# A change to a kernel

A Trainium2 kernel in raw Bass. Each change is traced through the code before it is run; then its result is given, and at the end why.

## The inputs

From the reference program:

~~~python
D_MODEL = 1024
BATCH = 1
SEQ = 256
DEPTH = 1
M_HEADS = 4
M_HEAD_DIM = 128
M_WIDTH = M_HEADS * M_HEAD_DIM
M_CONV = 4
M_CHUNK = 64
A_HEADS = 8
A_HEAD_DIM = 64
A_WIDTH = A_HEADS * A_HEAD_DIM
MOBA_BLOCK = 256
MOBA_TOPK = 3
Q_BLOCK = 64
ROPE_THETA = 10000.0
D_FF = ((8 * D_MODEL + 3 * 256 - 1) // (3 * 256)) * 256
N_MOD = 6
IN_SPLITS = (M_WIDTH, M_WIDTH, M_WIDTH, M_WIDTH, M_HEADS, M_HEADS, A_WIDTH, A_WIDTH, A_WIDTH, D_MODEL, D_MODEL)
D_IN = 4 * M_WIDTH + 2 * M_HEADS + 3 * A_WIDTH + 2 * D_MODEL
F_GATE_OFFSET = 4 * M_WIDTH + M_HEADS
RMS_EPS = 1e-6
POOL_WINDOWS = (2, 4, 8, 16)
N_POOL_GROUPS = len(POOL_WINDOWS)
POOL_GROUP_DIM = D_MODEL // 8
POOL_WIDTH = N_POOL_GROUPS * POOL_GROUP_DIM
SSD_WIDTH = D_MODEL
SSD_HEAD_DIM = 64
SSD_HEADS = SSD_WIDTH // SSD_HEAD_DIM
SSD_GROUPS = 2
HEADS_PER_GROUP = SSD_HEADS // SSD_GROUPS
SSD_STATE = 128
SSD_CONV = 4
SSD_CHUNK = 128
CONV_DIM = SSD_WIDTH + 2 * SSD_GROUPS * SSD_STATE
PEER_HEADS = 8
D_KEY = 256
def setup_inputs(seed=0):
    out = dict(first_inputs(seed))
    for name, value in second_inputs(seed + 1).items():
        if name != "x":
            out[name + "_2"] = value
    return out
def setup_inputs(seed=0):
    import zlib
    import numpy as np
    out = dict(_drawn_inputs(seed))
    spreads = {}
    factors = {'ada_b': 2.704,
     'norm1_g': 8.0,
     'norm2_g': 7.099,
     'conv_b': 64.0,
     'm_norm_g': 8.0,
     'norm_mix_2': 6.003,
     'norm_ffn_2': 22.064,
     'pool_b_2': 8.0,
     'pool_scale_2': 3.61,
     'conv_b_2': 21.836,
     'd_skip_2': 200.0,
     'ssd_norm_2': 36.118,
     'norm_final_2': 25.711}
    for name, (base, spread) in spreads.items():
        noise = np.random.default_rng([zlib.crc32(name.encode()), seed]).standard_normal(out[name].shape)
        drawn = base * np.exp(spread * noise) if base else spread * noise
        out[name] = jnp.asarray(drawn.astype(out[name].dtype))
    for name, factor in factors.items():
        out[name] = (out[name] * factor).astype(out[name].dtype)
    return out
~~~

## The kernel

This version passes the check below. Parts that the changes do not touch are left out, as marked.

~~~python
from contextlib import ExitStack, contextmanager
import concourse.bass as bass
from concourse import mybir
F32 = mybir.dt.float32
F32R = mybir.dt.float32r
F16 = mybir.dt.float16
I32 = mybir.dt.int32
U32 = mybir.dt.uint32
ALU = mybir.AluOpType
ACT = mybir.ActivationFunctionType
AX = mybir.AxisListType
P = 128
T = 256
NT = T // P
D = 1024
KC = D // P
MH, MD = 4, 128
# ... lines 18 to 40 left out
for _name, _width in (
    ("ada_b", 48), ("norm1", 8), ("norm2", 8), ("normf", 8), ("b_feat", Z_N), ("conv_w", 32), ("conv_b", 8),
    ("m_norm", 4), ("ada_b2", 48), ("norm_mix", 8), ("norm_ffn", 8), ("norm_final", 8), ("pool_b", 4),
    ("pool_scale", 4), ("conv_w2", 48), ("conv_b2", 12), ("d_skip", 8), ("ssd_norm", 8), ("b_i", 1), ("b_f", 1),
    ("dt_bias", 1), ("a_log", 1), ("inv_freq", 32),
):
    COLS[_name] = (sum(w for _, w in COLS.values()), _width)
NCOLS = sum(w for _, w in COLS.values())
STREAM = (("tok", 16), ("gates", 1), ("feat", 28), ("proj", 8), ("wout", 8), ("gateup", 44), ("down", 22),
          ("dt", 1), ("win2", 24), ("wout2", 12), ("query", 16), ("expert_down", 128), ("expert_up", 128))
UNITS = sum(n for _, n in STREAM)
SLOTS = 4
# ... lines 53 to 63 stand in the diff
MIX_FIRST = 152
GROUP = 4
GATE_BANKS = 3
GATE_SCALE = 2.0 ** 15
IOTA_BANK = 3
def starts(stages):
    at, n = {}, 0
    for name, count in stages:
# ... lines 72 to 91 left out
    before = {c: c.n for c in per}
# ... lines 93 to 101 left out
        self.eng, self.sem, self.count = eng, sem, Count()
# ... lines 103 to 106 left out
class Fill:
    def __init__(self, pe, psum, ready, drained):
        self.pe, self.psum, self.ready, self.drained, self.count = pe, psum, ready, drained, Count()
    def bank(self):
        n = self.count.n
        self.count.n += 1
        assert n >= BANKS or self.count.loop is None
        if n >= BANKS:
            self.pe.wait_ge(self.drained, self.count.value(BANKS))
        return self.psum[:, n % BANKS, :]
    def full(self, ins):
        ins.then_inc(self.ready, 1)
class Empty:
    def __init__(self, eng, psum, ready, drained):
        self.eng, self.psum, self.ready, self.drained, self.count = eng, psum, ready, drained, Count()
    def bank(self):
# ... lines 123 to 125 left out
        return self.psum[:, n % BANKS, :]
# ... lines 127 to 130 left out
def two_mixers_program(nc, x, c, c_2, pos, cols_in, bias_tok, pool_w, keys, ada, ada2, gates, tok, feat, proj,
                       wout, gateup, down, dt, win2, wout2, query, expert_down, expert_up, out):
    with ExitStack() as ctx:
        def sb(name, shape, dt=F32):
            return ctx.enter_context(nc.sbuf_tensor(name, shape, dt))
        sems = {}
        def sem(name):
            if name not in sems:
                sems[name] = ctx.enter_context(nc.semaphore(name))
            return sems[name]
        psA = ctx.enter_context(nc.psum_tensor("psA", [P, BANKS, 512], F32))
        psD = ctx.enter_context(nc.psum_tensor("psD", [P, BANKS, 512], F32))
# ... lines 143 to 147 left out
        RAW, HI, LO, X_AT, M_AT, H_AT, ARENA = 0, 4096, 6144, 8192, 10240, 12288, 16384
        raw = at_place("raw", RAW, SLOTS * 1024)
        w_hi = at_place("w_hi", HI, SLOTS * HALF, F32R)
        w_lo = at_place("w_lo", LO, SLOTS * HALF, F32R)
        xT = at_place("xT", X_AT, KC * T)[:, :].rearrange("p (k t) -> p k t", t=T)
        mT = at_place("mT", M_AT, KC * T)[:, :].rearrange("p (k t) -> p k t", t=T)
# ... lines 154 to 157 left out
        ident = sb("ident", [P, P])
        ones = sb("ones", [P, P])
# ... lines 160 to 162 left out
        mods = sb("mods", [P, 2, 48])
        scale_cols = sb("scale_cols", [P, 2, KC])
        eps = sb("eps", [P, 1])
# ... lines 166 to 235 left out
        after = ADA_SLOTS * D + 2 * D
# ... lines 237 to 270 left out
        u_hi, u_lo = [at_place(n, M_AT + k * 1024, 1024, F32R)[:, :].rearrange("p (k t) -> p k t", t=T)
                      for k, n in enumerate(("u_hi", "u_lo"))]
        U = arena[:, :].rearrange("p (e t) -> p e t", t=T)
# ... lines 274 to 286 left out
        roots = part(small, 224, 2, NT)
        inverses = part(small, 228, 2, NT)
# ... lines 289 to 320 left out
        pick_ps = psD[:, IOTA_BANK, 0:T].rearrange("p (a k) -> p a k", k=TOPK)
        iota_ps = psD[:, IOTA_BANK, T:T + NK]
        def col(name, j=0, n=1, parts=P):
            a, w = COLS[name]
            assert j + n <= w
            return cols[0:parts, a + j:a + j + n]
        def sel(h, heads):
            return ident[0:heads, h:h + 1].broadcast_to([heads, P])
# ... lines 329 to 336 left out
        def _(sp):
# ... lines 338 to 341 left out
            for z in range(2):
                sp.dma_start(xT[:, 4 * z:4 * z + 4, :], x[:, 4 * z:4 * z + 4, :]).then_inc(sem(f"x_in{z}"), 16)
            units, adas = Count(), Count()
            def load(src, width=1024):
                n = units.n
                units.n += 1
                if n >= 2 * SLOTS:
                    v = 2 * (n - (SLOTS if n >= 3 * SLOTS else 2 * SLOTS)) + 2
                    sp.wait_ge(lo_ready, v if units.loop is None else units.loop * 2 + v)
                own_place = SLOTS <= n < 2 * SLOTS
                dst = (raw_first if own_place else raw)[:, n % SLOTS * 1024:(n % SLOTS + 1) * 1024]
                if width < 1024:
                    dst = dst.rearrange("p (a n) -> p a n", n=width)
                sp.dma_start(dst, src).then_inc((raw_first_full if own_place else raw_full)[n % SLOTS], 16)
# ... lines 356 to 361 left out
            def stream(src, n, beside=None):
                turns, rest = divmod(n, 4)
                with repeat(sp, turns, {units: 4, adas: 4} if beside else {units: 4}) as i:
                    for j in range(4):
                        load(src(i * 4 + j))
                        if beside:
                            load_ada(beside(i * 4 + j))
                for j in range(turns * 4, n):
                    load(src(j))
            tok_chunks = tok.rearrange("(b q) p n -> p b q n", b=TOK_BLOCKS)
            for kc in range(KC):
                load_ada(ada[kc])
                load_ada(ada[KC + kc])
                load(tok_chunks[:, 0:2, kc // 2, kc % 2 * 512:kc % 2 * 512 + 512], 512)
                if kc % 2 == 0:
                    load(tok[8 + kc // 2])
            for q in range(4):
                load(tok[12 + q])
                if q >= 1:
                    load_ada(ada[adas.n])
            load(gates[0])
            ada_behind = (4, 5, 6, 7, 13, 14, 16, 17, 18, 19, 22, 23, 24, 25, 26)
            for u in range(Z_N):
                load(feat[u])
                if u in ada_behind:
                    load_ada(ada[adas.n])
                if u == 12:
                    sp.dma_start(c_row[:, 1, :], c_2.broadcast_to([P, D])).then_inc(sem("c_in"), 16)
            for u in range(8):
                load(proj[u])
                if u in (5, 7):
                    load_ada(ada[adas.n])
            for u in range(8):
                load(wout[u])
                if u in (0, 1, 5, 6):
                    load_ada(ada[adas.n])
            for u in range(4):
                load(gateup[u])
            for i in range(5):
                for j in range(8):
                    load(gateup[i * 8 + (j + 4)])
# ... lines 403 to 406 left out
            stream(lambda u: down[u], 8, lambda u: ada[u + 40])
            stream(lambda u: down[u + 8], 8, lambda u: ada2[u + 30])
            for j in range(6):
                load(down[16 + j])
                if j < 2:
                    load_ada(ada2[38 + j])
            load(dt[0])
            stream(lambda u: win2[u], XBC)
            for j in range(NPOOL):
                load(win2[XBC + KC + j])
            sp.wait_ge(d_drained, D_AT["down"] + 4)
            sp.dma_start(pool_wt, pool_w[:, :, :]).then_inc(sem("pool_w_in"), 16)
            sp.dma_start(keysT, keys[:, :, :]).then_inc(sem("keys_in"), 16)
            stream(lambda u: win2[u + XBC], KC)
            stream(lambda u: wout2[u], 12)
            for u in range(16):
                load(query[u])
# ... lines 424 to 430 stand in the diff
            sp.wait_ge(sem("out_stored"), 16 * (KC // 2))
        @block.gpsimd
        def _(pool):
            own = Own(pool, sem("pool_own"))
            own(nc.gpsimd.memset(ident[:, :], 0.0))
            own(nc.gpsimd.affine_select(out=ident[:, :], in_=ident[:, :], compare_op=ALU.not_equal, fill=1.0,
                                        base=0, pattern=[[-1, P]], channel_multiplier=1))
            own(nc.gpsimd.memset(mask_ts[:, :], 0.0))
# ... lines 439 to 443 left out
            nc.gpsimd.memset(ones[:, :], 1.0).then_inc(sem("consts"), 1)
            halves = Count()
            def lower_weights(n_units):
                for _ in range(2 * n_units):
                    n = halves.n
                    halves.n += 1
                    pool.wait_ge(hi_ready, halves.value())
                    s = n % SLOTS
                    nc.gpsimd.tensor_tensor(w_lo[:, s * HALF:(s + 1) * HALF], raw_half(n),
                                            w_hi[:, s * HALF:(s + 1) * HALF].bitcast(F32),
                                            ALU.subtract).then_inc(lo_ready, 1)
# ... lines 455 to 459 left out
            for first, n in ((0, DVE_FIRST), (DVE_LAST, MIX_FIRST + 2 - DVE_LAST),
                             (MIX_FIRST + 2, UNITS - DVE_LOWERS - MIX_FIRST - 2)):
                halves.n = 2 * first
                if first == MIX_FIRST + 2:
                    sum_heads()
                elif first:
                    pool.wait_ge(lo_ready, halves.n)
                peeled = n % 4 if first else n % 4 + 2 * SLOTS
# ... lines 468 to 473 stand in the diff
            own = Own(act, sem("act_own"))
            def silu_c(k):
                act.wait_ge(sem("c_in"), 16 * (k + 1))
                nc.scalar.activation(c_row[:, k, :], c_row[:, k, :], ACT.Silu).then_inc(sem("c_act"), 1)
            act.wait_ge(sem("c_in"), 16)
            nc.scalar.activation(c_one, c_one, ACT.Silu).then_inc(sem("c_one"), 1)
            act.wait_ge(sem("bias_in"), 16)
            rows = slice(0, TOK_BLOCKS)
# ... lines 482 to 486 left out
            def split_half():
# ... lines 488 to 496 left out
                nc.scalar.copy(w_hi[:, n % SLOTS * HALF:(n % SLOTS + 1) * HALF], raw_half(n)).then_inc(hi_ready, 1)
            def split(n_units=1):
                for _ in range(2 * n_units):
                    split_half()
            def table_of_roots():
                nc.scalar.activation(one_root, eps[:, 0:1], ACT.Sqrt)
            def square(src, sq, j, n, ready, signal):
                act.wait_ge(*ready)
                nc.scalar.activation(sq[:, j:j + n, :], src[:, j:j + n, :], ACT.Square,
                                     scale=D ** -0.5).then_inc(sem(signal), 1)
            def squares(src, sq, ready, signal="sq_ready"):
                for k in range(KC // 2):
                    square(src, sq, 2 * k, 2, ready(k), signal)
            def roots_of(name):
                if name == "ssq_both":
                    A.count.n += 1
                    act.wait_ge(a_ready, A_AT[name] + 1)
                    b = psA[:, A_AT[name] % BANKS, :]
                    sums = b[:, 0:2 * NT].rearrange("p (t c) -> p c t", c=2)
                    nc.scalar.activation(roots[:, 0, :], sums[:, 0, :], ACT.Sqrt,
                                         bias=eps[:, 0:1]).then_inc(sem("x_roots"), 1)
                    nc.scalar.activation(roots[:, 1, :], sums[:, 1, :], ACT.Sqrt,
                                         bias=eps_both).then_inc(sem("roots"), 1)
                else:
                    A.free(nc.scalar.activation(rms[:, :], A.bank()[:, 0:T], ACT.Sqrt, bias=eps[:, 0:1]))
            def norm_modulated(name, sq, shifts, ready=None, split_behind=None):
                if ready:
                    squares(xT[:, :, :], sq, ready)
                roots_of(name)
                for j in range(KC):
                    norm_modulated.n += 1
                    act.wait_ge(sem("xn_ready"), norm_modulated.n)
                    nc.scalar.activation(h_hi[:, j, :], sq[:, j, :], ACT.Identity, bias=shifts[:, j:j + 1],
                                         scale=1.0).then_inc(sem("h_hi"), 1)
# ... lines 531 to 534 left out
            for k in range(KC // 2):
                act.wait_ge(sem(f"x_in{k // 2}"), 16)
                nc.scalar.activation(xn[:, 2 * k:2 * k + 2, :], xT[:, 2 * k:2 * k + 2, :], ACT.Square,
                                     scale=D ** -0.5).then_inc(sem("x_squares"), 1)
            table_of_roots()
# ... lines 540 to 544 left out
            nc.scalar.activation(rms[:, :], psD[:, D_AT["ssq1"] % BANKS, 0:T], ACT.Sqrt,
                                 bias=eps[:, 0:1]).then_inc(d_drained, 1)
            def first_h(j):
                act.wait_ge(ada_used, 2 * j + 2)
                nc.scalar.activation(scale_cols[:, 0, j:j + 1], mods[:, 0, KC + j:KC + j + 1], ACT.Identity,
                                     bias=scale_b[:, j:j + 1], scale=col("norm1", j))
                own(nc.scalar.activation(mods[:, 0, j:j + 1], mods[:, 0, j:j + 1], ACT.Identity,
                                         bias=col("ada_b", j), scale=1.0))
                act.wait_ge(sem("x_inverted"), j + 1)
                own(nc.scalar.activation(xn[:, j, :], xn[:, j, :], ACT.Identity, bias=mods[:, 0, j:j + 1],
                                         scale=scale_cols[:, 0, j:j + 1]))
                nc.scalar.copy(h_hi[:, j, :], xn[:, j, :]).then_inc(sem("h_hi"), 1)
            act.wait_ge(sem("scale_b"), 1)
            for j in range(0, KC, 2):
                split(1)
                first_h(j)
                split(1)
                first_h(j + 1)
                split(1)
# ... lines 564 to 570 left out
            def log1p_exp(k, between=None):
                n = MH if k == 0 else SH
                act.wait_ge(sem("row_abs"), k + 1)
                nc.scalar.activation(r_e[0:n, :], r_abs[0:n, :], ACT.Exp, scale=-1.0).then_inc(sem("row_exp"), 1)
# ... lines 575 to 585 left out
            def qk_bias(j):
# ... lines 587 to 590 left out
                nc.scalar.activation(b[:, T:2 * T], b[:, 0:T], ACT.Identity,
                                     bias=col("b_feat", j)).then_inc(sem("qk_biased"), 1)
# ... lines 593 to 597 left out
            def m_silu(first):
                for j in range(first, first + 4):
                    act.wait_ge(d_drained, D_AT["qk"] + j + 1)
                    nc.scalar.activation(convT[:, j, :], convT[:, j, :], ACT.Silu,
                                         bias=col("conv_b", j)).then_inc(sem("m_qk"), 1)
            def softmax_exp(first):
                if first == 0:
                    act.wait_ge(sem("m_rows"), 1)
                    nc.scalar.activation(r_e[0:MH, :], r_t[0:MH, :], ACT.Exp, scale=-1.0).then_inc(sem("exp_m"), 1)
# ... lines 607 to 613 left out
            def m_decay_exp(first):
                act.wait_ge(sem("m_cols"), 1)
                for h in range(first, first + 2):
                    act.wait_ge(sem("m_args"), h + 1)
                    for t in range(NT):
                        a = mw[:, h, 0:T] if t == 0 else mw[:, h, T:3 * P]
                        nc.scalar.activation(a, a, ACT.Exp, bias=m_cols[:, 0, h, t:t + 1]).then_inc(sem("m_w"), 1)
# ... lines 621 to 623 left out
            def m_root():
                act.wait_ge(sem("m_ms"), 1)
                nc.scalar.activation(m_stat[:, 3, :], m_stat[:, 2, :], ACT.Sqrt,
                                     scale=1.0 / MD).then_inc(sem("m_rms"), 1)
# ... lines 628 to 638 left out
            for u in range(8, Z_N):
                split_half()
                A.free(nc.scalar.activation(zT[:, u, :], A.bank()[:, 0:T], ACT.Identity,
                                            bias=col("b_feat", u)))
# ... lines 643 to 659 left out
            def upper_m(j):
                act.wait_ge(d_drained, D_AT["proj"] + 2 * j + 2)
                nc.scalar.copy(h_hi[:, j, :], mT[:, j, :]).then_inc(sem("m_hi"), 1)
# ... lines 663 to 669 left out
            for j in range(KC):
                if j < KC - 1:
                    split(1)
                square(xT[:, :, :], xn, j, 1, (d_drained, D_AT["wout"] + j + 1), "x_squared")
# ... lines 674 to 692 left out
            nc.scalar.copy(ident_r, ident[:, :]).then_inc(sem("decay_consts"), 1)
# ... lines 694 to 701 left out
            squares(xT[:, :, :], xn2, lambda k: (d_drained, D_AT["down"] + k + 1))
# ... lines 703 to 707 left out
            nc.scalar.activation(a_col[0:SH, 0:1], col("a_log", parts=SH), ACT.Exp).then_inc(sem("a_exp"), 1)
            log1p_exp(1, split_half)
            def xbc_silu(j):
                act.wait_ge(d_drained, D_AT["xbc"] + j + 1)
                nc.scalar.activation(xbcT[:, j, :], xbcT[:, j, :], ACT.Silu,
                                     bias=col("conv_b2", j)).then_inc(sem("xbc"), 1)
# ... lines 714 to 718 left out
            for at, n in ((0, 0), (T, P)):
                nc.scalar.copy(u_rows[0:SH, at:at + T - n], r_u[0:SH, n:T]).then_inc(sem("u_upper"), 1)
# ... lines 721 to 731 left out
            for j in range(KC):
                split(1)
# ... lines 734 to 738 left out
            for h in range(SH):
# ... lines 740 to 742 left out
                nc.scalar.activation(ssd_w[:, h % 4, 0:T], b[:, 0:T], ACT.Exp, bias=s_cols[:, 0, 0, h:h + 1])
                A.free(nc.scalar.activation(ssd_w[:, h % 4, T:3 * P], b[:, T:3 * P], ACT.Exp,
                                            bias=s_cols[:, 0, 1, h:h + 1]))
# ... lines 746 to 749 left out
            table_of_roots()
            squares(mixT[:, NPOOL:MIXC, :], xn2, lambda k: (d_drained, D_AT["ssd"] + 2 * k + 2), "y_squares")
            split(1)
            A.count.n += 1
            nc.scalar.activation(rms[:, :], A.bank()[:, 0:T], ACT.Sqrt, bias=eps[:, 0:1]).then_inc(sem("y_roots"), 1)
            split(1)
            for j in range(NPOOL, MIXC):
                act.wait_ge(sem("ssd_normed"), j - NPOOL + 1)
                upper_mix(j)
                if j in (5, 7, 9):
                    split(1)
            split(6)
            squares(xT[:, :, :], xn2, lambda k: (d_drained, D_AT["wout2"] + k + 1))
            split(1)
            norm_modulated("ssq_ffn", xn2, mods[:, 1, 3 * KC:4 * KC])
            next_stage()
            for j in range(2 * QH):
                split(1)
# ... lines 768 to 773 left out
            def activate(dst):
                split(1)
                A.free(nc.scalar.activation(dst, A.bank()[:, 0:T], ACT.Gelu))
            with repeat(act, EARLY // 4, {A.count: 4, halves: 8}) as i:
                for j in range(4):
                    activate(U[:, i * 4 + j, :])
                    nc.scalar.copy(U[:, i * 4 + (j + P - LATE), :], ones[:, :].unsqueeze(1).broadcast_to([P, 2, P]))
            with repeat(act, 2, {A.count: 4, halves: 8}) as i:
                for j in range(4):
                    activate(U[:, i * 4 + (j + EARLY), :])
            act.wait_ge(sem("gate_args"), 1)
            nc.scalar.activation(late[:, 0:T], picked[:, 2, :], ACT.Exp, scale=-1.0).then_inc(sem("gate_exp"), 1)
# ... lines 786 to 788 left out
            def lower_hots(t):
                n = hots.n
                hots.n += 1
                for j in range(GROUP):
                    at = (GROUP + 1) * n + j + 2
                    act.wait_ge(sem("one_hots"), at if hots.loop is None else hots.loop * (GROUP + 1) + at)
                    nc.scalar.activation(hot_lo[:, n % GROUPS, j, :], hot[:, n % GROUPS, 1, j, :],
                                         ACT.Copy, scale=picksT[:, 3, bass.ds(t + j, 1)]).then_inc(sem("hot_lo"), 1)
            ones_n = Count()
            for j in range(EARLY + 8, P - LATE):
                activate(U[:, j, :])
                if j >= P - LATE - 2:
                    lower_hots((j - (P - LATE - 2)) * GROUP)
                if P - LATE - 6 <= j < P - LATE - 2:
                    if j == P - LATE - 6:
                        act.wait_ge(sem("picked"), 1)
                    for _ in range(2):
                        e = P - LATE + EARLY + 2 * ones_n.n
                        ones_n.n += 1
                        nc.scalar.copy(arena[:, e * T:(e + 2) * T],
                                       ones[:, :].unsqueeze(1).broadcast_to([P, 4, P])).then_inc(sem("last_ones"), 1)
            def activate_late(last=False):
                if not last:
                    split(1)
# ... lines 813 to 818 left out
            def u_upper(j, slot):
                nc.scalar.copy(u_hi[:, slot, :], U[:, j, :]).then_inc(sem("u_hi"), 1)
            def next_expert(j, slot):
                split(1)
                u_upper(j, slot)
# ... lines 824 to 826 left out
                    lower_hots(T - (2 - j) * GROUP)
            act.wait_ge(sem("gated"), T // GROUP)
            u_upper(0, 0)
            u_upper(1, 1)
            activate_late(last=True)
            split(1)
            next_stage()
            with repeat(act, (P - 4) // 4, {halves: 8}) as i:
                for j in range(4):
# ... lines 836 to 846 stand in the diff
            own = Own(dve, sem("dve_own"))
            V = nc.vector
            own(V.memset(eps_both, EPS * EPS))
            V.memset(eps[:, :], EPS).then_inc(sem("eps_set"), 1)
            own(V.memset(v_ext[:, :, :, MD:MD + 1], 1.0))
            dve.wait_ge(sem("consts"), 1)
            dve.wait_ge(sem("cols_in"), 16)
            ada_n = Count()
            def ada_block(which, j, c=None):
# ... lines 856 to 861 left out
                V.scalar_tensor_tensor(out=block, in0=block, scalar=1.0,
                                       in1=c_row[:, which, :] if c is None else c, op0=ALU.mult, op1=ALU.mult,
                                       accum_out=mods[:, which, bass.ds(j, 1)]).then_inc(ada_used, 1)
            lows = Count()
            def lower_weights(n_units=1):
                for _ in range(2 * n_units):
                    n = lows.n
                    lows.n += 1
                    dve.wait_ge(hi_ready, lows.value())
                    w = slice(n % SLOTS * HALF, (n % SLOTS + 1) * HALF)
                    V.tensor_tensor(w_lo[:, w], raw[:, n % 8 * HALF:(n % 8 + 1) * HALF], w_hi[:, w].bitcast(F32),
                                    ALU.subtract).then_inc(lo_ready, 1)
            def ada_bias(which, lo, hi, bias, blocks):
                dve.wait_ge(ada_used, blocks)
                own(V.tensor_tensor(mods[:, which, lo * KC:hi * KC], mods[:, which, lo * KC:hi * KC],
                                    col(bias, lo * KC, (hi - lo) * KC), ALU.add))
            def gains(which, k, vec, name):
                own(V.scalar_tensor_tensor(out=scale_cols[:, k, :], in0=mods[:, which, vec * KC:(vec + 1) * KC],
                                           scalar=1.0, in1=col(name, 0, KC), op0=ALU.add, op1=ALU.mult))
            def diagonal(dst, root_cols, inverse_cols, signal):
                own(V.reciprocal(inverse_cols, root_cols))
                for t in range(NT):
                    V.tensor_scalar(dst[:, t, :], ident[:, :], inverse_cols[:, t:t + 1], None,
                                    ALU.mult).then_inc(sem(signal), 1)
            def inverse_root(name):
                if name != "ssq_both":
                    inverse = rinv[:, :] if name != "ssq_ssd" else psA[:, A_AT[name] % BANKS, T:2 * T]
                    dve.wait_ge(*((sem("y_roots"), 1) if name == "ssq_ssd" else (a_drained, A_AT[name] + 1)))
                    own(V.reciprocal(inverse, rms[:, :]))
                    return inverse
                dve.wait_ge(sem("roots"), 1)
                diagonal(inv_diag, roots[:, 1, :], inverses[:, 1, :], "inv_diag")
                dve.wait_ge(sem("inv_rows"), 1)
                return psA[:, A_AT[name] % BANKS, T:2 * T]
            def scaled(dst, src, gain, inverse, signal):
                for j in range(KC):
                    V.scalar_tensor_tensor(out=dst[:, j, :], in0=src[:, j, :], scalar=gain[:, j:j + 1],
                                           in1=inverse, op0=ALU.mult, op1=ALU.mult).then_inc(sem(signal), 1)
            def norm_modulated(name, xn_, gain, shift):
                inverse = inverse_root(name)
                for j in range(KC + 1):
                    if j < KC:
                        V.scalar_tensor_tensor(out=xn_[:, j, :], in0=xT[:, j, :], scalar=gain[:, j:j + 1],
# ... lines 905 to 919 left out
            for t in range(NT):
                own(V.tensor_scalar(trig[:, 2, t, :], col("inv_freq", 0, 32), posf[:, t:t + 1], None, ALU.mult))
# ... lines 922 to 935 left out
            V.scalar_tensor_tensor(out=scale_b, in0=col("ada_b", KC, KC), scalar=1.0, in1=col("norm1", 0, KC),
                                   op0=ALU.add, op1=ALU.mult).then_inc(sem("scale_b"), 1)
            rows = slice(0, TOK_BLOCKS)
            V.tensor_copy(block_r[rows, :], ident[rows, 0:TOK_BLOCKS]).then_inc(sem("bias_lo"), 1)
# ... lines 940 to 948 left out
            def inverted(j):
                V.tensor_tensor(xn[:, j, :], xT[:, j, :], rinv[:, :], ALU.mult).then_inc(sem("x_inverted"), 1)
# ... lines 951 to 969 left out
            for b in range(2):
                for t in range(NT):
                    bank = Dr.bank()
                    turned = bank.rearrange("p (g d) -> p g d", d=32)
# ... lines 974 to 1134 left out
            def residual(j, bank, gate_col):
                return V.scalar_tensor_tensor(out=xT[:, j, :], in0=bank, scalar=gate_col[:, j:j + 1],
                                              in1=xT[:, j, :], op0=ALU.mult, op1=ALU.add)
# ... lines 1138 to 1217 left out
            dve.wait_ge(sem("u_upper"), 2)
# ... lines 1219 to 1315 left out
            with repeat(dve, QH, {own.count: NT * 20}) as h:
# ... lines 1317 to 1321 left out
                step(lambda t: V.tensor_tensor(cand[:, t, :, :],
                                               v16[:, t, 0, :].unsqueeze(2).broadcast_to([P, TOPK, TOPK]),
                                               v16[:, t, 1, :].unsqueeze(1).broadcast_to([P, TOPK, TOPK]), ALU.add))
# ... lines 1325 to 1330 left out
            for z in range(2):
# ... lines 1332 to 1334 left out
                for i in range(TOPK):
                    last = V.scalar_tensor_tensor(out=eq[:, i, :, :], in0=pick_ps, scalar=float(i),
                                                  in1=idx[:, :, z, i:i + 1].broadcast_to([P, NT * QH, TOPK]),
# ... lines 1338 to 1341 left out
            V.tensor_tensor(gates, top_v, top_v[:, :, 0:1].broadcast_to([P, NT * QH, TOPK]),
# ... lines 1343 to 1346 left out
            own(V.reciprocal(rsums, mx))
            own(V.tensor_tensor(gates, gates, rsums.unsqueeze(2).broadcast_to([P, NT * QH, TOPK]), ALU.mult))
# ... lines 1349 to 1351 left out
            own(V.scalar_tensor_tensor(out=inv_gates, in0=inv_gates, scalar=1e30,
                                       in1=mx.unsqueeze(2).broadcast_to([P, NT * QH, TOPK]),
# ... lines 1354 to 1359 left out
            def one_hots(t):
# ... lines 1361 to 1365 left out
                V.tensor_tensor(first, iota_ps.unsqueeze(1).broadcast_to([P, GROUP, NK]),
                                picksT[:, 0, bass.ds(t, GROUP)].unsqueeze(2).broadcast_to([P, GROUP, NK]),
# ... lines 1368 to 1372 left out
            def gate_experts(t):
# ... lines 1374 to 1376 left out
                u = U[:, :, bass.ds(t, GROUP)]
                g = psD[:, n % GATE_BANKS, :].rearrange("p (t e) -> p e t", t=GROUP)
                V.scalar_tensor_tensor(out=u, in0=g, scalar=1.0 / GATE_SCALE, in1=u, op0=ALU.mult,
                                       op1=ALU.mult).then_inc(sem("gated"), 1)
            def multiply_late(j):
# ... lines 1382 to 1384 left out
                b = psA[:, (A_AT["experts"] + P - LATE + late_n.n - 1) % BANKS, :]
                V.tensor_tensor(U[:, j, :], b[:, T:2 * T], U[:, j, :], ALU.mult).then_inc(a_drained, 1)
                dve.wait_ge(a_drained, late_n.value() + (A_AT["experts"] + P - LATE))
            one_hots(0)
            one_hots(GROUP)
            dve.wait_ge(a_drained, A_AT["experts"] + P - LATE)
# ... lines 1391 to 1407 left out
            def u_lower(j, slot, n):
                dve.wait_ge(sem("u_hi"), n)
                lower(u_lo[:, slot, :], U[:, j, :], u_hi[:, slot, :], "u_lo")
            multiply_late(P - 2)
            lower_weights()
            u_lower(0, 0, 1)
            multiply_late(P - 1)
            lower_weights()
            u_lower(1, 1, 2)
            with repeat(dve, (P - 4) // 4, {lows: 8}) as i:
                for j in range(4):
                    lower_weights()
                    u_lower(i * 4 + (j + 2), (j + 2) % 4, i * 4 + (j + 3))
            for j in range(P - 2, P):
                lower_weights()
                u_lower(j, j % 4, j + 1)
# ... lines 1424 to 1435 stand in the diff
            Dr = Fill(pe, psD, d_ready, d_drained)
            mm = nc.tensor.matmul
            halves = Count()
            norms = Count()
            def half():
                n = halves.n
                halves.n += 1
                pe.wait_ge(lo_ready, halves.value())
                s = slice(n % SLOTS * HALF, (n % SLOTS + 1) * HALF)
                return w_hi[:, s], w_lo[:, s]
# ... lines 1446 to 1450 left out
            def product(o, w, m, start, stop, opens=False):
                first = mm(o, w[0], m[0], start=start, stop=False, skip_group_check=True)
                if opens:
                    begun(first)
                mm(o, w[0], m[1], start=False, stop=False, skip_group_check=True)
                return mm(o, w[1], m[0], start=False, stop=stop, skip_group_check=True)
            def inverse_rows(o, diag, signal, n):
                for t in range(NT):
                    pe.wait_ge(sem(signal), n + t + 1)
                    last = mm(o[:, t * P:(t + 1) * P], ones[:, :], diag[:, t, :], start=True, stop=True)
                return last
            def ssq(src):
                b = A.bank()
                for j in range(KC):
                    if j % 2 == 0:
                        norms.n += 1
                        pe.wait_ge(sem("sq_ready"), norms.n)
                    last = mm(b[:, 0:T], ones[:, :], src[:, j, :], start=j == 0, stop=j == KC - 1)
                A.full(last)
            def ssq_both(src, weights, between):
                b = A.bank()
                for j in range(KC):
# ... lines 1473 to 1475 left out
                    for t in range(NT):
                        last = mm(b[:, 2 * t:2 * t + 2], src[:, j, t * P:(t + 1) * P], weights[:, j, :],
                                  start=j == 0 and t == 0, stop=j == KC - 1, skip_group_check=True)
# ... lines 1479 to 1481 left out
            def half_blocks(b, w, rhs, first, last, ready=None):
                for k in range(4):
                    if ready is not None:
                        pe.wait_ge(*ready(first + k))
                    done = product(b[:, 0:T], [part_[:, k * P:(k + 1) * P] for part_ in w],
                                   [part_[:, first + k, :] for part_ in rhs],
                                   start=first + k == 0, stop=last and k == 3, opens=k == 0)
                return done
            def unit(R, rhs, ready=None, beside=None):
                b = R.bank()
                for h in range(2):
                    done = half_blocks(b, half(), rhs, 4 * h, h == 1, ready)
                    if h == 1:
                        R.full(done)
                    if beside:
                        beside(h)
            def keep_clock(bank, n):
                for _ in range(n):
                    mm(bank[:, T:T + P], ones[:, :], ident[:, :], start=True, stop=True)
            def two_units(R0, R1, banks, rhs, ready):
                n = halves.n
                halves.n += 4
                def product_of(u, j):
                    h = n + 2 * u + j // 4
                    s = h % SLOTS * HALF + j % 4 * P
                    if j % 4 == 0:
                        pe.wait_ge(lo_ready, h + 1)
                    w = [part_[:, s:s + P] for part_ in (w_hi, w_lo)]
                    m = [part_[:, j, :] for part_ in rhs]
                    o = banks[u][:, 0:T]
                    first = mm(o, w[0], m[0], start=j == 0, stop=False, skip_group_check=True)
                    second = mm(o, w[0], m[1], start=False, stop=False, skip_group_check=True)
                    third = mm(o, w[1], m[0], start=False, stop=j == KC - 1, skip_group_check=True)
# ... lines 1515 to 1527 left out
            def columns(R, n, rhs, second=None, ends=True, ready=None):
# ... lines 1529 to 1533 left out
                if R.count.n < BANKS or ready:
# ... lines 1535 to 1545 left out
            def row_unit(banks, rhs, first, last, R, between=None):
                for h in range(2):
                    w = half()
                    for k in range(4):
# ... lines 1550 to 1552 left out
                        done = product(banks[n // 2][:, (n % 2) * T:(n % 2 + 1) * T],
# ... lines 1554 to 1733 left out
            def cb(g):
# ... lines 1735 to 1738 left out
                Dr.full(mm(b[:, T:3 * P], bs_[:, P:T], cs_[:, P:T], start=True, stop=True))
            def pooled(g):
# ... lines 1741 to 1743 left out
                Dr.full(mm(b[:, 0:T], pool_wt[:, g, :], (pool_b, pool_a)[g % 2][:, g, 16:PADDED],
# ... lines 1745 to 1753 left out
            def ssd_decay(h):
                b = A.bank()
                rows = slice(0, LOW_ROWS + SH)
                mm(b[:, 0:3 * P], picks_r[rows, h:h + 1].broadcast_to([LOW_ROWS + SH, P]), u_rows[rows, :],
                   start=True, stop=False, skip_group_check=True)
                A.full(mm(b[:, 0:3 * P], ident_r, mask_r, start=False, stop=True, skip_group_check=True))
            def ssd_pair(j):
                pe.wait_ge(sem("ssd_w"), j + 1)
                b = Dr.bank()
                for z in range(2):
# ... lines 1764 to 1766 left out
                    mm(o[:, 0:T], xs_tok[:, 0, h * SP:(h + 1) * SP], w[:, 0:T], start=True, stop=False,
                       skip_group_check=True)
                    last = mm(o[:, P:T], xs_tok[:, 1, h * SP:(h + 1) * SP], w[:, T:3 * P], start=False, stop=True,
                              skip_group_check=True)
# ... lines 1771 to 1784 left out
            def ssq_heads():
                b = A.bank()
                pe.wait_ge(sem("y_sums"), 1)
                A.full(mm(b[:, 0:T], ones[:, :], xn2[:, 0, :], start=True, stop=True))
            row_blocks(MIXC, (mix_hi, mix_lo), lambda k: (sem("mix_lo"), k + 1), ssq_heads)
            ssq(xn2)
            pe.wait_ge(sem("keys_in"), 16)
            def key_scores(j):
                pe.wait_ge(a_drained, A_AT["query"] + j + 1)
                b = Dr.bank()
                for t in range(NT):
                    last = mm(b[:, t * NK:(t + 1) * NK], xn2[:, j % 4, t * P:(t + 1) * P], keysT[:, j, :],
# ... lines 1797 to 1811 left out
            for src in [picked[:, z, :] for z in range(3)] + [low_over_high]:
                b = Dr.bank()
                for t in range(NT):
                    last = nc.tensor.transpose(b[:, t * P:(t + 1) * P], src[:, t * P:(t + 1) * P], ident[:, :])
# ... lines 1816 to 1819 left out
            def spread(_):
# ... lines 1821 to 1828 left out
                b = psD[:, n % GATE_BANKS, :]
                h = hot[:, n % GROUPS, :, :, :]
                for k in range(GROUP):
                    o = b[:, k * NK:(k + 1) * NK]
                    mm(o, h[:, 0, k, :], h[:, 1, k, :], start=True, stop=False)
                    last = mm(o, h[:, 0, k, :], hot_lo[:, n % GROUPS, k, :], start=False, stop=True)
                last.then_inc(sem("gate_banks"), 1)
            LATE_TURN = 12
            for _ in range(LATE % LATE_TURN - 2):
                unit(A, h_parts, beside=spread)
            with repeat(pe, LATE // LATE_TURN, {halves: 2 * LATE_TURN, A.count: LATE_TURN, groups: LATE_TURN}):
                for _ in range(LATE_TURN):
                    unit(A, h_parts, beside=spread)
# ... lines 1842 to 1848 stand in the diff
                    w = half()
                    for t in range(NT):
                        if first:
# ... lines 1852 to 1868 stand in the diff
                    j, t = 2 * k + n // NT, n % NT
# ... lines 1870 to 1876 stand in the diff
    from concourse.bass_utils import run_bass_kernel_spmd
    a = {k: np.asarray(v) for k, v in inputs.items()}
    f32 = np.float32
    def chunks(v):
        return v.reshape(-1, P).T
    def columns(w):
        n = w.shape[1] // P
        return np.ascontiguousarray(w.reshape(KC, P, n, P).transpose(2, 1, 0, 3)).reshape(n, P, D)
    def padded(at):
        out = np.zeros((D, P), f32)
# ... lines 1887 to 1893 left out
    tok = np.ascontiguousarray(tok.reshape(4, 4, 2, P, 512).transpose(0, 1, 3, 2, 4)).reshape(16, P, D)
    w_gate, w_up = a["w_gate"][0], a["w_up"][0]
    gate_up = np.stack([w_gate.reshape(D, FC, P), w_up.reshape(D, FC, P)], axis=2).reshape(D, 2 * FF)
# ... lines 1897 to 1899 left out
    down = np.ascontiguousarray(down.transpose(1, 3, 2, 0)).reshape(P, P, D)
    keys = np.stack([a["sub_keys1_2"][0], a["sub_keys2_2"][0]], axis=1)
    half = np.arange(32, dtype=f32) / f32(32)
    per_part = {
# ... lines 1904 to 1908 left out
        "norm_final": chunks(a["norm_final_2"]), "pool_b": a["pool_b_2"][0].T, "pool_scale": a["pool_scale_2"][0].T,
# ... lines 1910 to 1913 left out
        "inv_freq": np.broadcast_to(np.power(f32(10000.0), -half).astype(f32), (P, 32)),
# ... lines 1915 to 1918 left out
    arrays = {
# ... lines 1920 to 1928 left out
        "ada": np.ascontiguousarray(a["ada_w"][0].T).reshape(48, P, D),
        "ada2": np.ascontiguousarray(a["w_ada_2"][0].T).reshape(48, P, D),
# ... lines 1931 to 1935 left out
        "down": a["w_down"][0].reshape(FC, P, D),
        "win2": columns(win2),
        "wout2": a["w_out_2"][0].reshape(MIXC, P, D),
        "query": columns(a["w_query_2"][0]),
        "expert_down": down,
        "expert_up": a["expert_up_2"][0].reshape(P, P, D),
# ... lines 1942 to 1949 left out
    return np.ascontiguousarray(y.transpose(1, 0, 2).reshape(D, T).T)[None]
~~~

## The check

Each version is built for the chip and then run in the instruction-level simulator with its race detector on. The run must end, and the outputs must be finite and agree with the reference within bounds. A version can fail by a data race, a semaphore race, a deadlock, NaN or inf, wrong values, a read of memory that it has not written, or a refusal by the build. The simulator fills memory that was never written with NaN and refuses most reads of bytes that still belong to an earlier tile. The race detector takes semaphore waits and drains, with what follows from them, as order. Queue order serves between TensorE's matmuls and transposes, except in the row-tile case below; on another engine it does not order a compute instruction's write after an earlier compute instruction's read, whatever the distance. It also counts as data races, when nothing orders them, two engines on one PSUM bank and 32-partition quadrant, reads included; two matmuls from different row tiles of one tiling mode into one bank and quadrant; and two Pool instructions in which different Q7 cores both read or both write the same 16 partitions, the cores being counted from each operand's start partition. A wait on an engine's compute instruction covers its earlier compute instructions. Most reads of SBUF or PSUM bytes last written under another tensor's name are refused, padding included.

## Change 1, to the kernel above

~~~diff
--- before.py
+++ after.py
@@ -53,11 +53,12 @@
 HALF = 512
 RING_A = (("tok_v", 4), ("gates", 1), ("mixers", 40), ("ssq2", 1), ("gate", 22),
           ("ssq_both", 1), ("win2_pool", 4), ("win2_z", 8), ("ssd_decay", 16), ("x_scale", 1), ("ssq_ssd", 1), ("ssq_ffn", 1), ("query", 16),
-          ("experts", 128), ("ssq_final", 1))
+          ("experts", 128))
 RING_D = (("ssq1", 1), ("tok_qk", 4), ("qk", 8), ("attn_scores", 8), ("m_decay", 4), ("gate_cols", 1), ("m_scores", 4),
           ("m_out", 4), ("ymT", 4), ("proj", 16), ("wout", 8), ("up", 22), ("down", 4), ("dt", 1), ("xbc", 12), ("dt_cols", 1),
           ("xs_tok", 4), ("pool", 4), ("cb", 2), ("ssd", 8), ("wout2", 4), ("scores", 16), ("picksT", 4))
 BANKS = 4
+LAST_EXPERTS = 4
 DVE_LOWERS = 128
 DVE_FIRST = 61
 DVE_LAST = 127
@@ -424,7 +425,10 @@
                 if u % 2 == 1:
                     load_ada(ada2[u // 2 + 40])
             stream(lambda u: expert_down[u], 128)
-            stream(lambda u: expert_up[:, u, :], 128)
+            stream(lambda u: expert_up[:, u, :], 128 - LAST_EXPERTS)
+            for h in range(2):
+                for u in range(128 - LAST_EXPERTS, 128, 2):
+                    load(expert_up[:, u:u + 2, h * HALF:(h + 1) * HALF], HALF)
             for k in range(KC // 2):
                 sp.wait_ge(sem("y_ready"), 2 * k + 2)
                 sp.dma_start(out[:, 2 * k:2 * k + 2, :], mT[:, 2 * k:2 * k + 2, :]).then_inc(sem("out_stored"), 16)
@@ -468,6 +472,9 @@
                 lower_weights(peeled)
                 with repeat(pool, (n - peeled) // 4, {halves: 8}):
                     lower_weights(4)
+            pool.wait_ge(sem("final_squares"), 2)
+            own(nc.gpsimd.tensor_tensor(U[:, 0:2, :], U[:, 0:2, :], U[:, 2:4, :], ALU.add))
+            nc.gpsimd.tensor_tensor(U[:, 0, :], U[:, 0, :], U[:, 1, :], ALU.add).then_inc(sem("first_squares"), 1)
         @block.scalar
         def _(act):
             A = Empty(act, psA, a_ready, a_drained)
@@ -836,11 +843,22 @@
                     next_expert(i * 4 + (2 + j), (2 + j) % 4)
             for j in range(P - 2, P):
                 next_expert(j, j % 4)
+            table_of_roots()
+            def final_square(j, n):
+                act.wait_ge(sem("x_final"), j + n)
+                nc.scalar.activation(U[:, j:j + n, :], xT[:, j:j + n, :], ACT.Square,
+                                     scale=D ** -0.5).then_inc(sem("final_squares"), 1)
             for h in range(2):
                 act.wait_ge(sem("y_banks"), 2 * h + 1)
                 nc.scalar.copy(y_tok[:, 0, h * HALF:(h + 1) * HALF], psA[:, 2 * h, :]).then_inc(sem("y_first"), 1)
-            squares(xT[:, :, :], U[:, 0:KC, :], lambda k: (sem("x_final"), k + 1))
-            roots_of("ssq_final")
+                final_square(4 * h, 2)
+                if h == 0:
+                    final_square(2, 2)
+            final_square(6, 1)
+            final_square(7, 1)
+            act.wait_ge(sem("final_sums"), 1)
+            nc.scalar.activation(roots[:, 0, :], psA[:, 0, 0:2 * NT].rearrange("p (t c) -> p c t", c=2)[:, 0, :],
+                                 ACT.Sqrt, bias=eps[:, 0:1]).then_inc(sem("final_roots"), 1)
         @block.vector
         def _(dve):
             Dr = Empty(dve, psD, d_ready, d_drained)
@@ -1424,12 +1442,16 @@
             for h in range(2):
                 dve.wait_ge(sem("y_banks"), 2 * h + 2)
                 V.tensor_copy(y_tok[:, 1, h * HALF:(h + 1) * HALF], psA[:, 2 * h + 1, :]).then_inc(sem("y_second"), 1)
-            for k in range(BANKS):
-                dve.wait_ge(sem("y_turned"), k + 1)
-                b = psD[:, k, :]
-                residual(2 * k, b[:, 0:T], mods[:, 1, 5 * KC:6 * KC])
-                residual(2 * k + 1, b[:, T:2 * T], mods[:, 1, 5 * KC:6 * KC]).then_inc(sem("x_final"), 1)
-            scaled(mT, xT, col("norm_final", 0, KC), inverse_root("ssq_final"), "y_ready")
+                for k in range(2 * h, 2 * h + 2):
+                    dve.wait_ge(sem("y_turned"), k + 1)
+                    for z in range(2):
+                        residual(2 * k + z, psD[:, k, z * T:(z + 1) * T],
+                                 mods[:, 1, 5 * KC:6 * KC]).then_inc(sem("x_final"), 1)
+            dve.wait_ge(sem("final_roots"), 1)
+            V.reciprocal(inverses[:, 0, :], roots[:, 0, :]).then_inc(sem("final_inverse"), 1)
+            dve.wait_ge(sem("final_rows"), 1)
+            dve.wait_ge(sem("x_final"), KC)
+            scaled(mT, xT, col("norm_final", 0, KC), psA[:, 1, 0:T], "y_ready")
         @block.tensor
         def _(pe):
             A = Fill(pe, psA, a_ready, a_drained)
@@ -1842,7 +1864,7 @@
             unit(A, h_parts, beside=lambda _: spread(0))
             unit(A, h_parts)
             stage_ends()
-            def expert(j, n, first=False, last=False):
+            def expert(j, n, first=False):
                 pe.wait_ge(sem("u_lo"), n)
                 u = (u_hi[:, j % 4, :], u_lo[:, j % 4, :])
                 for h in range(2):
@@ -1852,17 +1874,13 @@
                             late_unit = P - BANKS + (2 * h + t - A_AT["experts"] - P) % BANKS
                             pe.wait_ge(a_drained, A_AT["experts"] + late_unit + 1)
                         done = product(psA[:, 2 * h + t, :], [part_[:, t * P:(t + 1) * P] for part_ in u], w,
-                                       start=first, stop=last, opens=t == 0)
-                        if last:
-                            done.then_inc(sem("y_banks"), 1)
+                                       start=first, stop=False, opens=t == 0)
             for j in range(4):
                 expert(j, j + 1, first=j == 0)
             with repeat(pe, P // 4 - 2, {halves: 8}) as i:
                 for j in range(4):
                     expert(j, i * 4 + (j + 5))
-            for j in range(4):
-                expert(j, P - 3 + j, last=j == 3)
-            for k in range(BANKS):
+            def turned(k):
                 pe.wait_ge(sem("y_first"), k // 2 + 1)
                 pe.wait_ge(sem("y_second"), k // 2 + 1)
                 for n in range(2 * NT):
@@ -1870,7 +1888,38 @@
                     last = nc.tensor.transpose(psD[:, k, n * P:(n + 1) * P], y_tok[:, t, j * P:(j + 1) * P],
                                                ident[:, :])
                 last.then_inc(sem("y_turned"), 1)
-            ssq(U[:, 0:KC, :])
+            for h in range(2):
+                for j in range(LAST_EXPERTS):
+                    if h == 0:
+                        pe.wait_ge(sem("u_lo"), P - LAST_EXPERTS + j + 1)
+                    w = half()
+                    for t in range(NT):
+                        u = [part_[:, j, t * P:(t + 1) * P] for part_ in (u_hi, u_lo)]
+                        done = product(psA[:, 2 * h + t, :], u, w, start=False, stop=j == LAST_EXPERTS - 1,
+                                       opens=t == 0)
+                        if j == LAST_EXPERTS - 1:
+                            done.then_inc(sem("y_banks"), 1)
+                    if h == 1 and j == 0:
+                        turned(0)
+                        turned(1)
+            turned(2)
+            turned(3)
+            def squares_in_columns(j, first=False, last=False):
+                for t in range(NT):
+                    done = mm(psA[:, 0, 2 * t:2 * t + 2], U[:, j, t * P:(t + 1) * P], ones[:, 0:2],
+                              start=first and t == 0, stop=last, skip_group_check=True)
+                return done
+            pe.wait_ge(sem("first_squares"), 1)
+            squares_in_columns(0, first=True)
+            for j in range(4, KC):
+                pe.wait_ge(sem("final_squares"), (3, 3, 4, 5)[j - 4])
+                done = squares_in_columns(j, last=j == KC - 1)
+            done.then_inc(sem("final_sums"), 1)
+            pe.wait_ge(sem("final_inverse"), 1)
+            for t in range(NT):
+                last = mm(psA[:, 1, t * P:(t + 1) * P], inverses[:, 0, t:t + 1].broadcast_to([P, P]), ident[:, :],
+                          start=True, stop=True)
+            last.then_inc(sem("final_rows"), 1)
 def kernel(**inputs):
     import numpy as np
     import concourse.bacc as bacc
~~~

### Trace

1. Hunks in order.
   - `RING_A` loses `("ssq_final", 1)`, and `LAST_EXPERTS = 4` is new.
   - SP: `stream(expert_up, 124)`, then four loads of `expert_up[:, u:u+2, h*HALF:(h+1)*HALF]`.
   - Pool: a wait on `final_squares`, two adds over `U[:, 0:4, :]`, and `first_squares`.
   - ACT: `table_of_roots`, `final_square`, and a Sqrt from psA bank 0 into `roots[:, 0, :]`.
   - DVE: the residuals move into the `h` loop, `x_final` counts by one, a reciprocal goes into `inverses[:, 0, :]`, and `scaled` reads psA bank 1.
   - PE: the last four experts run half by half, h outer and j inner. `turned(k)` is interleaved, sums go to psA bank 0 columns 0:4, and broadcast rows go to psA bank 1.

2. Ring table and loads. Is the unit count kept? The stream gives 31 turns of 4, which is 124. The tail adds u=124,126 for h=0 and again for h=1, making 128. Each tail load has source [128, 2, 512], and the destination of 1024 words is viewed as `"p (a n) -> p a n"` with n=512. The expert_up halves, numbered from 0, become: 248=(124,h0), 249=(125,h0), 250=(126,h0), 251=(127,h0), 252..255=(124..127,h1). PE takes them in exactly this order, so the data matches its consumer.

3. Pool adds. `final_squares` reaches 1 after chunks 0,1 and 2 after chunks 2,3. The wait at 2 therefore covers U[:, 0:4]. The first add gives U0+U2 and U1+U3, and the second gives the sum of all four. Every operand starts at partition 0, so each core stays on its own 16 partitions, and all operands are in SBUF. `own`'s body is left out, so whether it waits for completion is not printed.

4. ACT squares. The waits are `x_final` ≥ 2, 4, 6, 7, 8, and eight single increments come from DVE. U[:, 0:8] was read earlier by `u_upper` and `u_lower`. The write follows `x_final`, which follows `y_turned`, which follows PE's waits on `u_lo`, so those reads precede it. This closes on `act.wait_ge(sem("x_final"), j + n)`.

5. PSUM at the tail. `squares_in_columns(0, first=True)` opens bank 0 with start on t=0 only. Its bits are cleared over the whole bank, so t=1's first write into columns 2:4 overwrites, and the later ones add, as the Trainium skill states for accumulation on the PSUM page. Bank 0's y was read by ACT (`y_first`) and bank 1's by DVE (`y_second`), and `turned` waits for both. The ACT read of bank 0 follows `final_sums`, and the bank 1 write follows `final_inverse`. The waits for j=4..7 are 3, 3, 4, 5, matching the increments.

6. Weight ring against the new PE order. `half()` returns `w_hi[:, s], w_lo[:, s]` with `n % SLOTS` and SLOTS = 4, so only four halves exist at once. Absolute numbers: the STREAM counts sum to UNITS = 436, or 872 halves. The expert_up halves are 616..871, and 616 is a multiple of 4. Relative halves 251 and 255 therefore share slot 3, and 250 and 254 share slot 2.

7. Which unit does DVE lower before each `u_lo`? Pool's last range ends at UNITS - DVE_LOWERS = 308, so DVE lowers all 128 expert_up units. The printed DVE calls are one after `multiply_late(P - 2)`, one after `multiply_late(P - 1)`, 31·4 = 124 in the loop and 2 at the end: 128. The pair before `u_lower(127, 3, 128)` is thus unit 127, halves 254 and 255. `lower_weights` waits on `hi_ready` for each of them before DVE can reach `u_lower(127, ...)`. ACT's last `split(1)`, in `next_expert(127, 3)`, is likewise unit 127, and `u_upper(127)` stands behind it.

8. Does the old order fit? At a middle trip, expert 60 waits `u_lo` 61, which needs halves 120 and 121 prepared. Those occupy the slots of 116 and 117, used by expert 58, already consumed. The old expert 127 waits `u_lo` 128, which needs halves 254 and 255 in the slots of 250 and 251, used by expert 125, also consumed. That order leaves two experts of slack.

9. The new order by hand.
   - h=0, j=0: `u_lo` ≥ 125 needs unit 124 (halves 248, 249). Their slots come from 244 and 245 (expert 122), done.
   - j=1: `u_lo` ≥ 126 needs halves 250, 251. Their slots come from 246, 247 (expert 123), done.
   - j=2: `u_lo` ≥ 127 needs halves 252, 253. Their slots come from 248, 249, used at j=0 and j=1. At best this passes once both are reported finished.
   - j=3: `pe.wait_ge(sem("u_lo"), P - LAST_EXPERTS + j + 1)` is `u_lo` ≥ 128, which needs halves 254 and 255 split and lowered. Half 255 goes into slot 3, still held by half 251. PE reads half 251 only at j=3, after this very wait.

10. The cycle: PE at j=3 waits for `u_lo` 128. DVE must first lower half 255, and so waits for its `hi_ready`. ACT must overwrite slot 3 of `w_hi`, which is free only after PE has used half 251. PE uses half 251 only after the first wait. The wait that guards reuse of `w_hi` is among the left-out lines of `split_half`. A ring of four slots filled by ACT and drained by PE needs such a guard, and `begun(first)` on each opening product is the release on the PE side.

11. Could anything break the cycle? The two extra experts of lookahead would have to come from `u_upper` or `u_lower` running ahead of the weight work. The DVE lines for P-2 and P-1 are printed and unchanged: `lower_weights()` first, then `u_lower`. In `next_expert`, `split(1)` precedes `u_upper` as well. If the release for half 249 comes only from the opening matmul of half 250, the stop falls one step earlier, at j=2. If no guard existed, half 251 would be overwritten before use on every schedule, so the version has no correct execution either way.

12. Remaining places. The broadcast `inverses[:, 0, t:t+1].broadcast_to([P, P])` as stationary operand against `ident` yields rows of inverse values for each token, the wanted layout. The transposes of `turned(0)` and `turned(1)` placed after h=1, j=0 wait on `y_first` and `y_second`, both coming after `y_banks` 2. ACT could supply its copy only after finishing `next_expert(127)`, which step 10 shows it never does.

13. Weighing. The tail arithmetic, PSUM banks and counters agree where printed. The certain fault is that all four `u_lo` waits moved ahead of the second halves while the weight ring holds only four halves. It is met at the fourth last-expert of h=0, or one earlier, on every schedule. The forecast is a deadlock among PE, DVE and ACT.

Verdict before the run: it deadlocks (chance of passing: 4 in 100).

### Result

The version deadlocked.

~~~text
DeadlockException: Deadlock detected!
simulate(): machine quiescent with 21 timeline(s) still parked — deadlock:
  core 0 I-1145: parked on SemWait { wait: SyncWait { sync_type: semaphore, id: 146, ant_name: Some("final_squares"), wait_mode: sem_ge_imm, wait_value: Some(2), wait_reg: None }, receive_overhead_ns: 35 }
  core 0 I-11494: parked on SemWait { wait: SyncWait { sync_type: semaphore, id: 229, ant_name: Some("u_lo"), wait_mode: sem_ge_imm, wait_value: Some(127), wait_reg: None }, receive_overhead_ns: 12 }
  core 0 I-3281: parked on SemWait { wait: SyncWait { sync_type: semaphore, id: 126, ant_name: Some("half_used"), wait_mode: sem_ge_imm, wait_value: Some(875), wait_reg: None }, receive_overhead_ns: 8 }
  core 0 I-6335: parked on SemWait { wait: SyncWait { sync_type: semaphore, id: 124, ant_name: Some("hi_ready"), wait_mode: sem_ge_imm, wait_value: Some(870), wait_reg: None }, receive_overhead_ns: 7 }
[cut]
~~~

## Trying a fix

Steps 9 to 11 found it, with step 11's earlier stop: PE at `u_lo` 127, ACT at `half_used` 875, DVE at `hi_ready` 870. The order must supply activation pieces 126 and 127 before weight units 126 and 127, on both ACT and DVE. The message is cut.

~~~diff
--- before.py
+++ after.py
@@ -843,5 +843,6 @@
                     next_expert(i * 4 + (2 + j), (2 + j) % 4)
             for j in range(P - 2, P):
-                next_expert(j, j % 4)
+                u_upper(j, j % 4)
+            split(2)
             table_of_roots()
             def final_square(j, n):
@@ -1438,6 +1439,6 @@
                     u_lower(i * 4 + (j + 2), (j + 2) % 4, i * 4 + (j + 3))
             for j in range(P - 2, P):
-                lower_weights()
                 u_lower(j, j % 4, j + 1)
+            lower_weights(2)
             for h in range(2):
                 dve.wait_ge(sem("y_banks"), 2 * h + 2)
~~~

Unit 125's split likely waits until half 248 has begun, so experts 122 and 123 are finished and slots 2 and 3 of `u_hi` and `u_lo` are free. `u_lo` 128 then needs no weight beyond half 251. Counts stay: two units on each engine. The main risk is the left-out placement of `y_tok`: ACT may now write it before DVE has lowered unit 127. An unseen guard or a later fault in the new tail is the other. Chance of passing: 77 in 100.

The patched version passed the check.

The run confirms that the cycle is gone and that the new tail passes this check; the patched version was not run on a chip. The patch cures the fault, adds no wait and keeps the whole change. ACT and DVE now take pieces 126 and 127 ahead of their last weight work. The slot guard rests on left-out lines, as the forecast's "likely" marks. Neither moved loop was tested alone.

## Why change 1 failed

The deciding rule is a cyclic semaphore wait, found from code and message: a wait must not need work that is itself queued behind a slot released only after that wait. The Trainium skill lists unsatisfiable waits as a cause of hangs, so a chip would hang too. Here PE waits for `u_lo` 127 before it opens half 250. DVE must lower half 253 before it gives that count, and ACT must first split half 253 into the slot of half 249. PE had passed half 249 and ACT was still parked on `half_used`, which fits a release given by the opening of half 250; the lines of `begun` and of the guard are left out. Before the change expert 126 used halves 252 and 253 itself, and expert 125 had already opened half 250.

The trace in hindsight. The forecast was right. Steps 7 and 9 decided it, by tying `u_lo` to unit lowering and listing the slots.

Step 10 names true dependencies but the wrong place for the stop: "PE at j=3 waits for `u_lo` 128" and "DVE must first lower half 255". The message has PE at 127, j=2, and DVE at `hi_ready` 870, half 253. Step 9's "At best this passes" for j=2 was not met. Step 13 likewise puts j=3 first, though "or one earlier" covers the true place, from step 11's conditional. Step 12's "both coming after `y_banks` 2" is also wrong for `y_first`: ACT's copy at h=0 waits only for `y_banks` 1; this does not touch the verdict. Step 8's "two experts of slack" is too much: with the release at the next opening, half 253 needs half 250 opened, which expert 125 does directly before expert 126 waits.

Steps 10 and 11 rested on left-out release lines; the `half_used` wait confirms that a guard exists. Its value 875 cannot be recounted from printed lines. The patched version settles the tail arithmetic and banks for this check.

To carry over. When a consumer's order over a small ring changes, list for each wait the producer work queued before its increment, including unrelated ring slots, and check that the release of those slots does not itself stand behind that wait. Count the release at the instruction that gives it, which may belong to the next half.
